# A change to a kernel

A Trainium2 kernel in raw Bass. Each change is traced through the code before it is run; then its result is given, and at the end why.

## The inputs

From the reference program:

~~~python
D_MODEL = 1024
BATCH = 1
SEQ = 1024
DEPTH = 2
N_MIXERS = 2
N_HEADS = 8
HEAD_DIM = 64
V_DIM = 2 * HEAD_DIM
Q_BLOCK = 128
ROPE_THETA = 10000.0
CONV_WIDTH = 3
D_FF = 2816
RMS_EPS = 1e-5
N_ATTN_LAYERS = (DEPTH + N_MIXERS - 1) // N_MIXERS
N_CONV_LAYERS = (DEPTH + N_MIXERS - 2) // N_MIXERS
kernel_name = 'hybrid_diffattn_shortconv_encoder'
_drawn_inputs = setup_inputs
def setup_inputs(seed: int = 0) -> dict:
    key = jax.random.key(seed)
    ks = jax.random.split(key, 24)
    def nrm(k, shape, scale):
        return jax.random.normal(k, shape, dtype=jnp.float32) * scale
    NA, NC, L = N_ATTN_LAYERS, N_CONV_LAYERS, DEPTH
    x = nrm(ks[0], (BATCH, SEQ, D_MODEL), 1.0)
    positions = jnp.broadcast_to(jnp.arange(SEQ, dtype=jnp.int32), (BATCH, SEQ))
    return {
        'x': x,
        'positions': positions,
        'attn_norm_g': 1.0 + nrm(ks[1], (NA, D_MODEL), 0.02),
        'attn_w_qkv': nrm(ks[2], (NA, D_MODEL, 3 * D_MODEL), D_MODEL ** -0.5),
        'attn_lambda_q1': nrm(ks[3], (NA, HEAD_DIM), 0.1),
        'attn_lambda_k1': nrm(ks[4], (NA, HEAD_DIM), 0.1),
        'attn_lambda_q2': nrm(ks[5], (NA, HEAD_DIM), 0.1),
        'attn_lambda_k2': nrm(ks[6], (NA, HEAD_DIM), 0.1),
        'attn_subln_g': 1.0 + nrm(ks[7], (NA, V_DIM), 0.02),
        'attn_w_o': nrm(ks[8], (NA, D_MODEL, D_MODEL), D_MODEL ** -0.5),
        'conv_norm_g': 1.0 + nrm(ks[9], (NC, D_MODEL), 0.02),
        'conv_w_in': nrm(ks[10], (NC, D_MODEL, 3 * D_MODEL), D_MODEL ** -0.5),
        'conv_w': nrm(ks[11], (NC, CONV_WIDTH, D_MODEL), CONV_WIDTH ** -0.5),
        'conv_w_out': nrm(ks[12], (NC, D_MODEL, D_MODEL), D_MODEL ** -0.5),
        'ffn_norm_g': 1.0 + nrm(ks[13], (L, D_MODEL), 0.02),
        'ffn_w_up': nrm(ks[14], (L, D_MODEL, 2 * D_FF), D_MODEL ** -0.5),
        'ffn_conv_w': nrm(ks[15], (L, CONV_WIDTH, 2 * D_FF), CONV_WIDTH ** -0.5),
        'ffn_conv_b': nrm(ks[16], (L, 2 * D_FF), 0.02),
        'ffn_w_down': nrm(ks[17], (L, D_FF, D_MODEL), D_FF ** -0.5),
        'final_norm_g': 1.0 + nrm(ks[18], (D_MODEL,), 0.02),
    }
def setup_inputs(seed=0):
    import zlib
    import numpy as np
    out = dict(_drawn_inputs(seed))
    spreads = {}
    factors = {'attn_lambda_q2': 35.789,
     'attn_subln_g': 2.86,
     'conv_norm_g': 2.721,
     'ffn_norm_g': 2.842,
     'ffn_conv_b': 2.929,
     'final_norm_g': 8.422}
    for name, (base, spread) in spreads.items():
        noise = np.random.default_rng([zlib.crc32(name.encode()), seed]).standard_normal(out[name].shape)
        drawn = base * np.exp(spread * noise) if base else spread * noise
        out[name] = __import__('jax').numpy.asarray(drawn.astype(out[name].dtype))
    for name, factor in factors.items():
        out[name] = (out[name] * factor).astype(out[name].dtype)
    return out
~~~

## The kernel

This version passes the check below. Parts that the changes do not touch are left out, as marked.

~~~python
from contextlib import ExitStack
import numpy as np
import concourse.bass as bass
from concourse import mybir
F32 = mybir.dt.float32
F32R = mybir.dt.float32r
I32 = mybir.dt.int32
ALU = mybir.AluOpType
ACT = mybir.ActivationFunctionType
AX_X = mybir.AxisListType.X
P = 128
D = 1024
S = 1024
KT = D // P
HALF = 512
# ... lines 16 to 18 left out
HEADS = 8
HD = 64
VD = 2 * HD
QT = S // P
EPS = 1e-5
THETA = 10000.0
LAMBDA_INIT = 0.2
# ... lines 26 to 31 left out
C_CONV = C_FFN + 2 * FT * 2 * 4
C_SUBG = C_CONV + KT * 3
N_PARAM = C_SUBG + 1
C_FREQ, C_SIGN, C_IDENT, C_EPSI = 0, 1, 2, 2 + P
N_CONST = 2 + 2 * P
T_QKV = 0
T_WO = T_QKV + 3 * HEADS
# ... lines 39 to 43 left out
def wait(eng, sem, value):
    if isinstance(value, int) and value <= 0:
        return
    eng.wait_ge(sem, value)
def build(nc, x_in, positions, weights, params_in, consts_in, lams_in, out):
    ctx = ExitStack()
    with ctx:
        def sb(name, shape, dt=F32, stack=ctx):
            return stack.enter_context(nc.sbuf_tensor(name, shape, dt))
        def sem(name):
            return ctx.enter_context(nc.semaphore(name))
        q_dram = nc.dram_tensor("q_scratch", (HEADS, P, S), F32, kind="Internal").ap()
        k_dram = nc.dram_tensor("k_scratch", (HEADS, P, S), F32, kind="Internal").ap()
        v_dram = nc.dram_tensor("v_scratch", (HEADS, P, S), F32, kind="Internal").ap()
        X = sb("X", [P, KT, S])
        XGh = sb("XGh", [P, KT, S], F32R)
        XGl = sb("XGl", [P, KT, S], F32R)
        Wraw = sb("Wraw", [P, 2, 1024])
        Wh = sb("Wh", [P, 2, 1024], F32R)
        Wl = sb("Wl", [P, 2, 1024], F32R)
        R = sb("R", [P, S])
        acc = sb("acc", [P, S])
        sq = sb("sq", [P, 2, S])
        cu = sb("cu", [P, S + 2])
        par = sb("par", [P, N_PARAM])
        con = sb("con", [P, N_CONST])
        ones = sb("ones", [P, P])
        lam = sb("lam", [P, 8])
# ... lines 72 to 76 left out
        with ExitStack() as one:
            Yh = sb("Yh", [P, KT, S], F32R, one)
            Yl = sb("Yl", [P, KT, S], F32R, one)
        with ExitStack() as two:
            Hh = sb("Hh", [P, 2, S], F32R, two)
            Hl = sb("Hl", [P, 2, S], F32R, two)
# ... lines 83 to 86 left out
        PS = ctx.enter_context(nc.psum_tensor("PS", [P, 4096], F32))
        ident = con[:, C_IDENT:C_IDENT + P]
        raws = (rawg, rawv)
        cos_r, sin_r, rot_a, rot_b, q_res, k_res, v_res, vt_res = (X[:, t, :] for t in range(KT))
# ... lines 91 to 98 stand in the diff
        ot3 = sq[:, 0:1, 6 * P:8 * P]
        dg = cu[:, 0:QT * P]
        lams = cu[:, 0:4 * HD]
        def slot(s):
            return PS[:, s * 1024:(s + 1) * 1024]
        def gcol(norm, kt):
            return par[:, C_NORM + norm * KT + kt:C_NORM + norm * KT + kt + 1]
        w_in = [sem("w_in0"), sem("w_in1")]
# ... lines 107 to 112 stand in the diff
        N = [dict(x=sem(f"n{n}_x_final"), hi=sem(f"n{n}_hi"), lo=sem(f"n{n}_lo"), sq=sem(f"n{n}_sq"),
                  used=sem(f"n{n}_sq_used"), sum=sem(f"n{n}_sum"), root=sem(f"n{n}_root"), r=sem(f"n{n}_r"))
             for n in range(5)]
        final_out = sem("final_out")
        qkv_done, v_out, rot_read, rot_sum = sem("qkv_done"), sem("v_out"), sem("rot_read"), sem("rot_sum")
        vt_done, vt_out, q_out, k_out = sem("vt_done"), sem("vt_out"), sem("q_out"), sem("k_out")
        q_st, k_st, v_st = sem("q_stored"), sem("k_stored"), sem("v_stored")
        tab, sin_done = sem("rotary_tables"), sem("sin_done")
        lam_sum, lam_exp, lam_done = sem("lam_sum"), sem("lam_exp"), sem("lam_done")
        land_in = [sem(f"landed{r}") for r in range(5)]
        kh_made, kl_made, qh_made, ql_made = sem("kh_made"), sem("kl_made"), sem("qh_made"), sem("ql_made")
        vh_made, vl_made = sem("vh_made"), sem("vl_made")
        s_done, mx_done, nb_done, e_done = sem("s_done"), sem("mx_done"), sem("nb_done"), sem("e_done")
# ... lines 126 to 131 stand in the diff
        dense_done = [sem("dense0_done"), sem("dense1_done")]
        c_done, c_free, cu_made, ct_mid, ct_made = (sem("conv_mm_done"), sem("conv_mm_free"), sem("cu_made"),
                                                    sem("ct_mid"), sem("ct_made"))
        cy_made, cyh, cyl, c_pad = sem("cy_made"), sem("cyh_made"), sem("cyl_made"), sem("conv_pad")
        F = [{k: sem(f"f{l}_{k}") for k in ("done", "free", "mid", "tap", "conv", "silu", "h", "hh", "hl", "pad")}
             for l in range(2)]
        block = ctx.enter_context(nc.Block())
        def load_tile(eng, n, s):
            wait(eng, w_lo, n - 1)
            eng.dma_start(Wraw[:, s, :], weights[bass.ds(n, 1)].rearrange("a p n -> p (a n)")).then_inc(w_in[s], 16)
# ... lines 142 to 145 left out
        def split_lo(pool, n, s):
            pool.wait_ge(w_hi, n + 1)
            pool.tensor_tensor(Wl[:, s, :], Wraw[:, s, :], Wh[:, s, :].bitcast(F32), ALU.subtract).then_inc(w_lo, 1)
        def products(pe, ps, wh, wl, mh, ml, first, last):
            for w, m, begin in ((wh, mh, first), (wh, ml, False), (wl, mh, False)):
                for h in range(2):
                    ins = pe.matmul(ps[:, h * HALF:(h + 1) * HALF], w, m[:, h * HALF:(h + 1) * HALF],
                                    start=begin, stop=last and w is wl)
            return ins
        def full_job(pe, n, s, ps_slot, mh, ml, done, ready=None):
            pe.wait_ge(w_lo, n + 1)
            for kt in range(KT):
# ... lines 158 to 161 left out
                ins = products(pe, slot(ps_slot), Wh[:, s, c], Wl[:, s, c], mh[:, kt, :], ml[:, kt, :],
                               kt == 0, kt == KT - 1)
            ins.then_inc(done, 1)
        def square_sum(pe, n):
            pe.wait_ge(N[n]["used"], KT)
            for h in range(2):
                ins = pe.matmul(slot(3)[:, h * HALF:(h + 1) * HALF], ones[:, :], acc[:, h * HALF:(h + 1) * HALF],
# ... lines 169 to 186 left out
        def norm_sum(pool, n, kt):
            pool.wait_ge(N[n]["sq"], kt + 1)
            if kt == 0:
                ins = pool.tensor_copy(acc[:, :], sq[:, 0, :])
            else:
                pool.wait_ge(N[n]["used"], kt)
                ins = pool.tensor_tensor(acc[:, :], acc[:, :], sq[:, kt % 2, :], ALU.add)
            ins.then_inc(N[n]["used"], 1)
        def norm_root(act, n):
            act.wait_ge(N[n]["sum"], 1)
            act.activation(sq[:, 0, :], slot(3), ACT.Sqrt, bias=epsb[:, 0:1], scale=1.0 / D).then_inc(N[n]["root"], 1)
        def norm_r(dve, n):
            dve.wait_ge(N[n]["root"], 1)
            dve.reciprocal(R[:, :], sq[:, 0, :]).then_inc(N[n]["r"], 1)
# ... lines 201 to 207 stand in the diff
            return (not first or q >= 0) and (not tail or q < QT)
        def on(q, first, tail):
# ... lines 210 to 221 stand in the diff
        def up_tile(g, j, first):
            return j if first else 4 + (g - 1) * 6 + (0, 3, 4, 5)[j]
        def down_job(g, m, final):
            return 4 + g * 12 + m + (0 if final else 1)
        def down_tile(g, d, final):
            return 4 + g * 6 + d + (0 if final else 1)
        @block.sync
        def _(sp):
            sp.dma_start(X[:, 0, :], x_in[0]).then_inc(x_in_sem[0], 16)
# ... lines 231 to 274 stand in the diff
            with sp.Fori(T_WO // 2 + 1, T_END // 2) as pair:
                load_tile(sp, pair * 2, 0)
                load_tile(sp, pair * 2 + 1, 1)
            for kt in range(KT):
                sp.wait_ge(final_out, kt + 1)
                sp.dma_start(out[kt], X[:, kt, :]).then_inc(stored, 16)
            sp.wait_ge(stored, 16 * KT)
        @block.tensor
        def _(pe):
            def v_transpose(h):
                pe.wait_ge(v_out, h + 1)
                wait(pe, vt_out, h)
                for t in range(KT):
                    ins = pe.transpose(slot(3)[:, t * P:(t + 1) * P], v_res[:, t * P:(t + 1) * P], ident)
                ins.then_inc(vt_done, 1)
            def qkv_pair(pair, first):
                for a in range(2):
                    h = pair * 2 + a
                    n = pair * 6 + a * 3
                    wait(pe, v_out, h)
                    full_job(pe, n, a, 0, XGh, XGl, qkv_done,
                             (N[0]["hi"], N[0]["lo"]) if first and a == 0 else None)
                    if first and a == 0:
                        square_sum(pe, 0)
                    wait(pe, rot_read, 2 * h - 1)
                    full_job(pe, n + 1, (a + 1) % 2, 1, XGh, XGl, qkv_done)
                    if first and a == 0:
                        pe.wait_ge(N[0]["root"], 1)
                    v_transpose(h)
                    wait(pe, rot_read, 2 * h)
                    full_job(pe, n + 2, a, 2, XGh, XGl, qkv_done)
            pe.wait_ge(ones_set, 1)
            pe.wait_ge(small_in, 48)
# ... lines 308 to 324 stand in the diff
                wait(pe, al_made, i)
                for t in range(KT):
                    ins = pe.transpose(slot(2)[:, t * P:(t + 1) * P], P1[q % 4][:, t * P:(t + 1) * P], ident)
                ins.then_inc(t_done, 1)
            def values(h, u, quarter, part):
                b = quarter % 2
# ... lines 331 to 345 stand in the diff
                wait(pe, ln_done, u)
                pe.matmul(slot(3)[:, HALF:HALF + 2 * P], ones[:, :], osq, start=True, stop=False)
                for t in range(2):
                    b = 2 * quarter + t
# ... lines 350 to 359 stand in the diff
                    subln_sum(h * 4 + (ii - 6) // 2, (ii - 6) // 2 % 4)
                if on(ii - 4, first, tail):
                    values(h, h * 4 + (ii - 4) // 2, (ii - 4) // 2 % 4, 0)
                if on(ii - 5, first, tail):
                    values(h, h * 4 + (ii - 5) // 2, (ii - 5) // 2 % 4, 1)
            pe.wait_ge(v_out, HEADS)
            pe.wait_ge(rot_read, 2 * HEADS)
            pe.wait_ge(vt_out, HEADS)
# ... lines 368 to 377 left out
            pe.wait_ge(yh_made, 4 * HEADS)
            pe.wait_ge(yl_made, 4 * HEADS)
            dense(0, T_WO)
            def ffn(l, base, norm):
                f = F[l]
                def up(g, j, first=False):
                    if not first:
# ... lines 385 to 391 stand in the diff
                        d, s = m // 4, (m // 4 + (0 if final else 1)) % 2
                        if m % 4 == 0:
                            pe.wait_ge(w_lo, base + down_tile(g, d, final) + 1)
                        ps = (m + (0 if final else 1)) % 4
                        if final and m >= 4:
# ... lines 397 to 403 stand in the diff
                        ins.then_inc(f["done"], 1)
                pe.wait_ge(N[norm]["x"], KT - 1)
                up(0, 0, True)
# ... lines 407 to 409 left out
                pe.wait_ge(N[norm]["root"], 1)
# ... lines 411 to 437 left out
        def _(act):
# ... lines 439 to 447 left out
            def qkv_pair(pair, first):
                for a in range(2):
                    h = pair * 2 + a
                    for j in range(3):
                        c = 3 * a + j
                        split_hi(act, pair * 3 + (c + 2) // 2, c % 2, qkv_done, pair * 6 + c + 1)
                        if first and c == 0:
                            norm_root(act, 0)
# ... lines 456 to 483 stand in the diff
                                   scale=SCALE, accum_out=rsum[:, 0, ii:ii + 1]).then_inc(e_done, 1)
                    act.wait_ge(nb_done, 2 * i + 2)
                    wait(act, t_done, i - 3)
                    act.activation(P1[ii % 4], slot(1), ACT.Exp, bias=nb[:, 2 * (ii % 2) + 1:2 * (ii % 2) + 2],
                                   scale=SCALE, accum_out=rsum[:, 1, ii:ii + 1]).then_inc(e_done, 1)
                if lagged(ii - 2, first, tail):
                    q = (ii - 2) % QT
                    act.wait_ge(t_done, i - 1)
                    if q % 2 == 0:
                        wait(act, pv_done, h * 4 + (ii - 2) // 2 - 1)
                    act.activation(Ah[q // 2 % 2][:, :, q % 2 * P:(q % 2 + 1) * P],
                                   slot(2).rearrange("p (t n) -> p t n", n=P), ACT.Copy).then_inc(ah_made, 1)
                if on(ii - 6, first, tail):
                    u = h * 4 + (ii - 6) // 2
                    act.wait_ge(ss_done, u + 1)
                    act.activation(z, slot(3)[:, HALF:HALF + 2 * P], ACT.Ln, scale=1.0 / VD).then_inc(ln_done, 1)
                    act.wait_ge(ln_done, u + 1)
                    act.activation(z, z, ACT.Exp, scale=-0.5).then_inc(z_done, 1)
                if on(ii - 5, first, tail):
                    u = h * 4 + (ii - 5) // 2
                    act.wait_ge(pv_done, u + 1)
                    wait(act, o_scaled, u)
                    act.activation(osb, slot(3)[:, 0:2 * P], ACT.Copy).then_inc(o_copied, 1)
                    wait(act, ss_done, u)
                    act.activation(osq, slot(3)[:, 0:2 * P], ACT.Square).then_inc(o_sq, 1)
                if on(ii - 8, first, tail):
                    u, uq = h * 4 + (ii - 8) // 2, (ii - 8) // 2
# ... lines 511 to 520 stand in the diff
                for kt in range(KT):
                    w_hi_static(base + kt + 2, dense_done[d], kt + 1)
                    norm_act(act, norm, kt)
            dense(0, T_WO, 1)
            def ffn(l, base, norm):
# ... lines 526 to 528 left out
                def up(g, j, first):
# ... lines 530 to 536 left out
                    if kind == 0:
                        wait(act, f["h"], 2 * g + ht)
                        dst = Tg[:, :]
                    else:
                        wait(act, f["hl"], 2 * g + ht - 1)
                        dst = Tv[:, ht, :]
# ... lines 543 to 583 left out
        def _(dve):
            dve.memset(epsb[:, :], EPS)
            dve.memset(ones[:, :], 1.0).then_inc(ones_set, 1)
            dve.wait_ge(small_in, 48)
            for kt in range(KT):
                norm_lo(dve, 0, kt)
# ... lines 590 to 595 stand in the diff
            tabled(2, dve.tensor_scalar(k_, ang, 1.0 / (2.0 * np.pi), MAGIC, ALU.mult, ALU.add))
            tabled(3, dve.tensor_scalar(k_, k_, -MAGIC, None, ALU.add))
            for t in range(3):
                tabled(4 + t, dve.scalar_tensor_tensor(out=ang, in0=k_, scalar=-TWO_PI[t], in1=ang,
                                                       op0=ALU.mult, op1=ALU.add))
            tabled(7, dve.tensor_scalar(k_, ang, float(np.pi / 2), -2.0 * np.pi, ALU.is_gt, ALU.mult))
            tabled(8, dve.scalar_tensor_tensor(out=k_, in0=ang, scalar=float(np.pi / 2), in1=k_,
                                               op0=ALU.add, op1=ALU.add))
            tabled(9, dve.tensor_scalar(k_, k_, PI_IN, -PI_IN, ALU.min, ALU.max))
# ... lines 605 to 610 stand in the diff
            def rotate(n_done, n_rot, ps_slot, res, out_sem, h, st_sem, before, count):
                dve.wait_ge(qkv_done, n_done)
                wait(dve, before, count)
                dve.tensor_tensor(rot_a, slot(ps_slot), cos_r, ALU.mult).then_inc(rot_sum, 1)
                for q in range(4):
                    o, i = slice(32 * q, 32 * q + 32), slice(32 * (q ^ 1), 32 * (q ^ 1) + 32)
                    ins = dve.tensor_tensor(rot_b[o], slot(ps_slot)[i], sin_r[o], ALU.mult)
                ins.then_inc(rot_read, 1)
                dve.wait_ge(rot_sum, n_rot)
                dve.wait_ge(rot_read, n_rot)
                wait(dve, st_sem, h * 16)
                dve.tensor_tensor(res, rot_a, rot_b, ALU.add).then_inc(out_sem, 1)
            def qkv_head(h):
                dve.wait_ge(qkv_done, 3 * h + 1)
                wait(dve, vt_done, h)
# ... lines 626 to 655 stand in the diff
                        dve.reduce_max(mx[:, b:b + 1], slot(c), axis=AX_X).then_inc(mx_done, 1)
                        dve.wait_ge(mx_done, 2 * i + c + 1)
                        dve.tensor_scalar(nb[:, b:b + 1], mx[:, b:b + 1], -SCALE, None, ALU.mult).then_inc(nb_done, 1)
                if lagged(ii - 1, first, tail):
# ... lines 660 to 663 left out
                    wait(dve, a_done, i - 1)
                    dve.scalar_tensor_tensor(out=coef[:, 1:2], in0=rsum[:, 0, q:q + 1], scalar=lam[:, 4:5],
                                             in1=coef[:, 0:1], op0=ALU.mult, op1=ALU.mult).then_inc(co_done, 1)
                    dve.wait_ge(co_done, 2 * i)
                    dve.scalar_tensor_tensor(out=P1[q % 4], in0=P1[q % 4], scalar=coef[:, 1:2],
                                             in1=P0[q % 2], op0=ALU.mult, op1=ALU.add).then_inc(a_done, 1)
                if on(ii - 9, first, tail):
                    u, uq = h * 4 + (ii - 9) // 2, (ii - 9) // 2
                    dve.wait_ge(yh_made, u + 1)
                    dst = bass.ds(h + uq // 4, 1), slice(uq % 4 * 2 * P, (uq % 4 + 1) * 2 * P)
                    dve.scalar_tensor_tensor(out=Yl[:, dst[0], dst[1]], in0=ot3, scalar=lam[:, 5:6],
                                             in1=Yh[:, dst[0], dst[1]].bitcast(F32), op0=ALU.mult, op1=ALU.subtract
                                             ).then_inc(yl_made, 1)
                if on(ii - 7, first, tail):
                    u = h * 4 + (ii - 7) // 2
# ... lines 679 to 693 stand in the diff
                dve.tensor_tensor(X[:, kt, :], slot(ps_slot), X[:, kt, :], ALU.add).then_inc(N[norm]["x"], 1)
                if norm < 4 and kt:
                    norm_lo(dve, norm, kt - 1)
# ... lines 697 to 701 left out
            def ffn(l, norm):
                f = F[l]
                for t in (rawg, rawv):
                    dve.memset(t[:, 0:1], 0.0)
                    ins = dve.memset(t[:, S + 1:S + 2], 0.0)
# ... lines 707 to 709 left out
                def up(g, j, first):
# ... lines 711 to 713 left out
                    dve.tensor_tensor(raw[:, 1:S + 1], slot(j), R[:, :], ALU.mult).then_inc(f["free"], 1)
# ... lines 715 to 734 left out
                        dve.tensor_tensor(X[:, m, :], slot((m + 1) % 4), X[:, m, :], ALU.add).then_inc(f["free"], 1)
# ... lines 736 to 776 left out
            for kt in range(KT):
                dve.scalar_tensor_tensor(out=X[:, kt, :], in0=X[:, kt, :], scalar=gcol(4, kt), in1=R[:, :],
                                         op0=ALU.mult, op1=ALU.mult).then_inc(final_out, 1)
        @block.gpsimd
        def _(pool):
            norm_sum(pool, 0, 0)
            split_lo(pool, 0, 0)
# ... lines 784 to 799 stand in the diff
                    wait(pool, dg_done, i - 1)
# ... lines 801 to 809 stand in the diff
                    split_lo(pool, base + kt + 2, kt % 2)
                    norm_sum(pool, norm, kt)
            def ffn(base, norm):
                with pool.Fori((base + 2) // 2, (base + 2 * FT + 2 * GROUPS) // 2) as pair:
# ... lines 814 to 832 left out
def _ffn_tiles(w_up, w_down):
    up, down = _up_tiles(w_up), _down_tiles(w_down)
# ... lines 835 to 858 left out
    lams = np.concatenate([a["attn_lambda_q1"][0], a["attn_lambda_k1"][0], a["attn_lambda_q2"][0],
                           a["attn_lambda_k2"][0]])
# ... lines 861 to 864 left out
    ins = {
        "x_tiles": a["x"][0].T.reshape(KT, P, S), "positions": a["positions"][0], "weights": weights,
        "params": params, "consts": consts, "lams": lams,
    }
# ... lines 869 to 877 left out
~~~

## The check

Each version is built for the chip and then run in the instruction-level simulator with its race detector on. The run must end, and the outputs must be finite and agree with the reference within bounds. A version can fail by a data race, a semaphore race, a deadlock, NaN or inf, wrong values, a read of memory that it has not written, or a refusal by the build. The simulator fills memory that was never written with NaN and refuses most reads of bytes that still belong to an earlier tile.

## Change 1, to the kernel above

~~~diff
--- before.py
+++ after.py
@@ -91,8 +91,17 @@
         P0 = [X[:, 0, :], X[:, 1, :]]
         P1 = [X[:, 2, :], X[:, 3, :], R[:, :], sq[:, 1, :]]
         land = [X[:, 4 + r, :] for r in range(4)] + [acc[:, :]]
-        Kh, Kl, Qs = ([XGh[:, 2 * t + c, :] for c in range(2)] for t in range(3))
-        Vh, Vl = XGh[:, 6, :], XGh[:, 7, :]
+        Kh = [[Yh[:, 6 + c, :] for c in range(2)], [XGh[:, c, :] for c in range(2)]]
+        Kl = [[Yl[:, 6 + c, :] for c in range(2)], [XGh[:, 2 + c, :] for c in range(2)]]
+        Q_later, Q_first = [XGh[:, 4, :], XGh[:, 5, :]], [Yh[:, 5, :], Yl[:, 5, :]]
+        V = [XGh[:, 6, :], XGh[:, 7, :]]
+        land_first = [sq[:, 0, :], sq[:, 1, :]]
+        def is_first(h):
+            return isinstance(h, int) and h == 0
+        def is_last(h):
+            return isinstance(h, int) and h == HEADS - 1
+        def Q_of(h):
+            return Q_first if is_first(h) else Q_later
         Ah = [XGl[:, 2 * b:2 * b + 2, :].rearrange("p a (t n) -> p (a t) n", n=2 * P) for b in range(2)]
         Al = [XGl[:, 4 + 2 * b:6 + 2 * b, :].rearrange("p a (t n) -> p (a t) n", n=2 * P) for b in range(2)]
         osq, osb, z, ot = (sq[:, 0, t * 2 * P:(t + 1) * 2 * P] for t in range(4))
@@ -107,6 +116,7 @@
         w_hi, w_lo = sem("w_hi"), sem("w_lo")
         x_in_sem = [sem(f"x_in{k}") for k in range(KT)]
         x_again = [sem(f"x_again{k}") for k in range(2)]
+        first_in = [sem("k_first"), sem("q_first"), sem("v_first")]
         small_in, ones_set, pos_in = sem("small_in"), sem("ones_set"), sem("pos_in")
         lam_ch = sem("lam_ch")
         stored = sem("stored")
@@ -126,6 +136,7 @@
         co_done, a_done, t_done = sem("coef_done"), sem("a_done"), sem("t_done")
         ah_made, al_made = sem("ah_made"), sem("al_made")
         s0sq_done, dg_done = sem("s0sq_done"), sem("dg_done")
+        pv_half = sem("pv_half")
         pv_done, o_copied, o_sq, ss_done = sem("pv_done"), sem("o_copied"), sem("o_squared"), sem("ss_done")
         ln_done, z_done, o_scaled = sem("ln_done"), sem("z_done"), sem("o_scaled")
         yh_made, yl_made = sem("yh_made"), sem("yl_made")
@@ -201,7 +212,7 @@
             dve.wait_ge(N[n]["r"], 1)
         def ffn_col(l, g, ht, kind, c):
             k = C_FFN + ((l * FT + ht) * 2 + kind) * 4 + c
-            return par[:, k:k + 1] if isinstance(g, int) and g == 0 else par[:, bass.ds(g * 16 + k, 1)]
+            return par[:, k:k + 1] if is_first(g) else par[:, bass.ds(g * 16 + k, 1)]
         def conv_col(ft, c):
             return par[:, bass.ds(ft * 3 + (C_CONV + c), 1)]
         def lagged(q, first, tail):
@@ -210,12 +221,15 @@
             return q % 2 == 0 and lagged(q, first, tail)
         def run_steps(eng, step, last):
             for ii in range(QT):
-                step(0, ii, first=True)
-            with eng.Fori(1, HEADS) as h:
-                for ii in range(QT):
-                    step(h, ii)
+                step(0, ii, first=True, parity=0)
+            with eng.Fori(0, HEADS // 2 - 1) as pair:
+                for a in range(2):
+                    for ii in range(QT):
+                        step(pair * 2 + (1 + a), ii, parity=1 - a)
+            for ii in range(QT):
+                step(HEADS - 1, ii, parity=1)
             for ii in range(QT, last + 1):
-                step(HEADS - 1, ii, tail=True)
+                step(HEADS - 1, ii, tail=True, parity=1)
         LAST = GROUPS - 1
         def up_job(g, j, first):
             return j if first else 4 + (g - 1) * 12 + (0, 9, 10, 11)[j]
@@ -231,44 +245,71 @@
             sp.dma_start(par[:, :], params_in).then_inc(small_in, 16)
             sp.dma_start(con[:, :], consts_in).then_inc(small_in, 16)
             load_tile(sp, 0, 0)
+            sp.dma_start(lams, lams_in.partition_broadcast(P)).then_inc(small_in, 16)
             for kt in range(1, KT):
                 sp.dma_start(X[:, kt, :], x_in[kt]).then_inc(x_in_sem[kt], 16)
             load_tile(sp, 1, 1)
-            sp.dma_start(lams, lams_in.partition_broadcast(P)).then_inc(small_in, 16)
             sp.wait_ge(N[0]["lo"], KT)
             sp.wait_ge(N[0]["used"], KT)
             sp.dma_start(rot_a.bitcast(I32), positions.partition_broadcast(P)).then_inc(pos_in, 16)
-            with sp.Fori(0, HEADS // 2) as pair:
+            def whole(dram, h):
+                return dram[bass.ds(h, 1)].rearrange("a p n -> p (a n)")
+            def load_part(dst, dram, h, c, landed):
+                for half in range(2):
+                    sp.dma_start(dst[half * HD:(half + 1) * HD, :],
+                                 dram[bass.ds(h, 1), c * HD:(c + 1) * HD, :].rearrange("a p n -> p (a n)")
+                                 ).then_inc(landed, 16)
+            def qkv_head(h, a):
+                n = h * 3
+                load_tile(sp, n + 2, a % 2)
+                load_tile(sp, n + 3, (a + 1) % 2)
+                sp.wait_ge(q_out, h + 1)
+                sp.dma_start(whole(q_dram, h), q_res).then_inc(q_st, 16)
+                load_tile(sp, n + 4, a % 2)
+                sp.wait_ge(vt_out, h + 1)
+                sp.dma_start(whole(v_dram, h), vt_res).then_inc(v_st, 16)
+                sp.wait_ge(k_out, h + 1)
+                sp.dma_start(whole(k_dram, h), k_res).then_inc(k_st, 16)
+            for a in range(2):
+                qkv_head(a, a)
+            sp.wait_ge(N[0]["r"], 1)
+            sp.wait_ge(k_st, 16)
+            for c in range(2):
+                load_part(land_first[c], k_dram, 0, c, first_in[0])
+            sp.wait_ge(v_st, 16)
+            sp.dma_start(land[4], whole(v_dram, 0)).then_inc(first_in[2], 16)
+            for a in range(2):
+                qkv_head(2 + a, a)
+            sp.wait_ge(kl_made, 2)
+            sp.wait_ge(q_st, 16)
+            for c in range(2):
+                load_part(land_first[c], q_dram, 0, c, first_in[1])
+            with sp.Fori(2, HEADS // 2) as pair:
                 for a in range(2):
-                    h = pair * 2 + a
-                    n = pair * 6 + a * 3
-                    load_tile(sp, n + 2, a % 2)
-                    load_tile(sp, n + 3, (a + 1) % 2)
-                    sp.wait_ge(q_out, h + 1)
-                    sp.dma_start(q_dram[bass.ds(h, 1)].rearrange("a p n -> p (a n)"), q_res).then_inc(q_st, 16)
-                    load_tile(sp, n + 4, a % 2)
-                    sp.wait_ge(vt_out, h + 1)
-                    sp.dma_start(v_dram[bass.ds(h, 1)].rearrange("a p n -> p (a n)"), vt_res).then_inc(v_st, 16)
-                    sp.wait_ge(k_out, h + 1)
-                    sp.dma_start(k_dram[bass.ds(h, 1)].rearrange("a p n -> p (a n)"), k_res).then_inc(k_st, 16)
+                    qkv_head(pair * 2 + a, a)
+            sp.wait_ge(k_st, 16 * HEADS)
             sp.wait_ge(q_st, 16 * HEADS)
-            sp.wait_ge(k_st, 16 * HEADS)
             sp.wait_ge(v_st, 16 * HEADS)
-            def load_head(h):
+            def load_k(h):
                 for c in range(2):
-                    for r, dram, made in ((c, k_dram, kl_made), (2 + c, q_dram, ql_made)):
-                        wait(sp, made, 2 * h + c - 1)
-                        for half in range(2):
-                            sp.dma_start(X[half * HD:(half + 1) * HD, 4 + r, :],
-                                         dram[bass.ds(h, 1), c * HD:(c + 1) * HD, :].rearrange("a p n -> p (a n)")
-                                         ).then_inc(land_in[r], 16)
-                wait(sp, vl_made, h)
-                sp.dma_start(land[4], v_dram[bass.ds(h, 1)].rearrange("a p n -> p (a n)")).then_inc(land_in[4], 16)
-            load_head(0)
-            with sp.Fori(1, HEADS) as h:
-                load_head(h)
+                    sp.wait_ge(kl_made, 2 * h + c - 1)
+                    load_part(land[c], k_dram, h, c, land_in[c])
+            def load_q(h):
+                for c in range(2):
+                    sp.wait_ge(ql_made, 4 * h + c - 1)
+                    load_part(land[2 + c], q_dram, h, c, land_in[2 + c])
+            def load_v(h):
+                sp.wait_ge(vl_made, 2 * h)
+                sp.dma_start(land[4], whole(v_dram, h)).then_inc(land_in[4], 16)
+            load_k(1)
+            load_q(1)
+            load_v(1)
+            with sp.Fori(2, HEADS) as h:
+                load_k(h)
+                load_q(h)
+                load_v(h)
             sp.wait_ge(kl_made, 2 * HEADS)
-            sp.wait_ge(ql_made, 2 * HEADS)
+            sp.wait_ge(ql_made, 4 * HEADS)
             sp.dma_start(X[:, 4:8, :], x_in[4:8].rearrange("k p n -> p k n")).then_inc(x_again[1], 16)
             sp.wait_ge(t_done, HEADS * QT)
             sp.dma_start(X[:, 0:4, :], x_in[0:4].rearrange("k p n -> p k n")).then_inc(x_again[0], 16)
@@ -308,17 +349,18 @@
             qkv_pair(0, True)
             with pe.Fori(1, HEADS // 2) as pair:
                 qkv_pair(pair, False)
-            def scores(h, i, q):
+            def scores(h, i, q, parity):
                 for c in range(2):
                     if q == 0:
                         pe.wait_ge(kl_made, 2 * h + c + 1)
-                        pe.wait_ge(ql_made, 2 * h + c + 1)
+                    if q % 4 == 0:
+                        pe.wait_ge(ql_made, 4 * h + q // 2 + c + 1)
                     wait(pe, e_done, 2 * i + c - 1)
                     for half in range(2):
                         cols = slice(half * HALF, (half + 1) * HALF)
-                        qs = Qs[c][:, q * P:(q + 1) * P]
-                        pe.matmul(slot(c)[:, cols], qs, Kh[c][:, cols], start=True, stop=False)
-                        ins = pe.matmul(slot(c)[:, cols], qs, Kl[c][:, cols], start=False, stop=True)
+                        qs = Q_of(h)[c][:, q * P:(q + 1) * P]
+                        pe.matmul(slot(c)[:, cols], qs, Kh[parity][c][:, cols], start=True, stop=False)
+                        ins = pe.matmul(slot(c)[:, cols], qs, Kl[parity][c][:, cols], start=False, stop=True)
                     ins.then_inc(s_done, 1)
             def transposes(i, q):
                 pe.wait_ge(a_done, i + 1)
@@ -331,15 +373,14 @@
                 if part == 0:
                     pe.wait_ge(al_made, 2 * u + 2)
                     wait(pe, o_sq, u)
-                    if quarter == 0:
-                        pe.wait_ge(vl_made, h + 1)
+                if quarter == 0:
+                    pe.wait_ge(vl_made, 2 * h + part + 1)
                 for t in range(4 * part, 4 * part + 4):
                     c = slice(t * P, (t + 1) * P)
                     for w, m in ((0, Ah[b]), (0, Al[b]), (1, Ah[b])):
                         first, last = t == 0 and w == 0 and m is Ah[b], t == KT - 1 and w == 1
-                        ins = pe.matmul(slot(3)[:, 0:2 * P], (Vh, Vl)[w][:, c], m[:, t, :], start=first, stop=last)
-                if part == 1:
-                    ins.then_inc(pv_done, 1)
+                        ins = pe.matmul(slot(3)[:, 0:2 * P], V[w][:, c], m[:, t, :], start=first, stop=last)
+                ins.then_inc((pv_half, pv_done)[part], 1)
             def subln_sum(u, quarter):
                 pe.wait_ge(o_sq, u + 1)
                 pe.wait_ge(dg_done, 2 * u + 2)
@@ -350,10 +391,10 @@
                     ins = pe.matmul(slot(3)[:, HALF + t * P:HALF + (t + 1) * P], ones[:, :],
                                     dg[:, b * P:(b + 1) * P], start=False, stop=t == 1)
                 ins.then_inc(ss_done, 1)
-            def step(h, ii, first=False, tail=False):
+            def step(h, ii, first=False, tail=False, parity=0):
                 i = h * QT + ii
                 if not tail:
-                    scores(h, i, ii)
+                    scores(h, i, ii, parity)
                 if lagged(ii - 2, first, tail):
                     transposes(i - 2, (ii - 2) % QT)
                 if on(ii - 6, first, tail):
@@ -385,7 +426,17 @@
                         pe.wait_ge(f["free"], up_job(g, j, first) - 3)
                     full_job(pe, up_tile(g, j, first) + base, j % 2, j, XGh, XGl, f["done"],
                              (N[norm]["hi"], N[norm]["lo"]) if first and j == 0 else None)
+                def last_down_ahead():
+                    pe.wait_ge(f["hh"], 2 * LAST + 1)
+                    pe.wait_ge(f["hl"], 2 * LAST + 1)
+                    pe.wait_ge(w_lo, base + down_tile(LAST, 0, True) + 1)
+                    for m in range(4):
+                        pe.wait_ge(f["free"], down_job(LAST, m, True) - 3)
+                        c = slice(2 * m * P, (2 * m + 1) * P)
+                        products(pe, slot(m), Wh[:, 0, c], Wl[:, 0, c], Hh[:, 0, :], Hl[:, 0, :], True, False)
                 def down(g, final=False):
+                    if final:
+                        last_down_ahead()
                     pe.wait_ge(f["hh"], 2 * g + 2)
                     pe.wait_ge(f["hl"], 2 * g + 2)
                     for m in range(KT):
@@ -397,7 +448,7 @@
                             pe.wait_ge(N[norm + 1]["x"], m - 3)
                         else:
                             pe.wait_ge(f["free"], down_job(g, m, final) - 3)
-                        for k in range(2):
+                        for k in ((1,) if final and m < 4 else (0, 1)):
                             c = slice((2 * (m % 4) + k) * P, (2 * (m % 4) + k + 1) * P)
                             ins = products(pe, slot(ps), Wh[:, s, c], Wl[:, s, c], Hh[:, k, :], Hl[:, k, :],
                                            k == 0, k == 1)
@@ -456,28 +507,44 @@
                             act.wait_ge(tab, 10)
                             act.activation(sin_r, sin_r, ACT.Sin).then_inc(sin_done, 1)
                             act.activation(cos_r, cos_r, ACT.Sin).then_inc(sin_done, 1)
+                            act.wait_ge(lam_sum, 4)
+                            act.activation(lam[:, 2:4], lam[:, 0:2], ACT.Exp).then_inc(lam_exp, 1)
                         if j == 1:
                             act.wait_ge(vt_done, h + 1)
                             wait(act, v_st, h * 16)
                             act.activation(vt_res, slot(3), ACT.Copy).then_inc(vt_out, 1)
-            qkv_pair(0, True)
-            with act.Fori(1, HEADS // 2) as pair:
-                qkv_pair(pair, False)
+            for pair in range(HEADS // 2):
+                qkv_pair(pair, pair == 0)
+                if pair == 1:
+                    for c in range(2):
+                        act.wait_ge(first_in[0], 64)
+                        act.activation(Kh[0][c], land_first[c], ACT.Copy).then_inc(kh_made, 1)
+                if pair == 2:
+                    act.wait_ge(first_in[1], 64)
+                    for part in range(2):
+                        for c in range(2):
+                            cols = slice(part * HALF, (part + 1) * HALF)
+                            act.activation(Q_first[c][:, cols], land_first[c][:, cols], ACT.Copy).then_inc(qh_made, 1)
             act.preload_act_table_set("natural_log_exp_and_others")
-            act.wait_ge(lam_sum, 4)
-            act.activation(lam[:, 2:4], lam[:, 0:2], ACT.Exp).then_inc(lam_exp, 1)
-            def head_start(h):
-                for c in range(2):
-                    wait(act, s_done, h * 2 * QT + c - 1)
-                    act.wait_ge(land_in[c], 32 * (h + 1))
-                    act.activation(Kh[c], land[c], ACT.Copy).then_inc(kh_made, 1)
-                    act.wait_ge(land_in[2 + c], 32 * (h + 1))
-                    act.activation(Qs[c], land[2 + c], ACT.Copy).then_inc(qh_made, 1)
-            def step(h, ii, first=False, tail=False):
+            def k_hi(h, parity, c):
+                if not (isinstance(h, int) and h == 1):
+                    act.wait_ge(s_done, 16 * (h - 1))
+                act.wait_ge(land_in[c], 32 * h)
+                act.activation(Kh[parity][c], land[c], ACT.Copy).then_inc(kh_made, 1)
+            def q_hi(h, c, part):
+                cols = slice(part * HALF, (part + 1) * HALF)
+                if not (isinstance(h, int) and h == 1):
+                    act.wait_ge(s_done, 16 * h + c + 8 * part - 9)
+                act.wait_ge(land_in[2 + c], 32 * h)
+                act.activation(Q_later[c][:, cols], land[2 + c][:, cols], ACT.Copy).then_inc(qh_made, 1)
+            def v_hi(h, part):
+                cols = slice(part * HALF, (part + 1) * HALF)
+                wait(act, (pv_half, pv_done)[part], 4 * h)
+                act.wait_ge(*((first_in[2], 16) if is_first(h) else (land_in[4], 16 * h)))
+                act.activation(V[0][:, cols], land[4][:, cols], ACT.Copy).then_inc(vh_made, 1)
+            def step(h, ii, first=False, tail=False, parity=0):
                 i = h * QT + ii
                 if not tail:
-                    if ii == 0:
-                        head_start(h)
                     act.wait_ge(nb_done, 2 * i + 1)
                     wait(act, a_done, i - 1)
                     act.activation(P0[ii % 2], slot(0), ACT.Exp, bias=nb[:, 2 * (ii % 2):2 * (ii % 2) + 1],
@@ -511,10 +578,16 @@
                     act.wait_ge(o_scaled, u + 1)
                     act.activation(Yh[:, bass.ds(h + uq // 4, 1), uq % 4 * 2 * P:(uq % 4 + 1) * 2 * P], ot3, ACT.Copy,
                                    scale=lam[:, 5:6]).then_inc(yh_made, 1)
-                if not tail and ii == 3:
-                    wait(act, pv_done, 4 * h)
-                    act.wait_ge(land_in[4], 16 * (h + 1))
-                    act.activation(Vh, land[4], ACT.Copy).then_inc(vh_made, 1)
+                if tail:
+                    return
+                if ii in (3, 4):
+                    v_hi(h, ii - 3)
+                if ii in (0, 1) and not first:
+                    q_hi(h, ii, 1)
+                if ii in (1, 2) and not is_last(h):
+                    k_hi(h + 1, 1 - parity, ii - 1)
+                if ii in (4, 5) and not is_last(h):
+                    q_hi(h + 1, ii - 4, 0)
             act.wait_ge(lam_done, 2)
             run_steps(act, step, 14)
             def dense(d, base, norm):
@@ -590,6 +663,14 @@
             def tabled(count, ins):
                 ins.then_inc(tab, 1)
                 dve.wait_ge(tab, count)
+            for c in range(2):
+                pr = cu[:, 4 * HD + c * HD:4 * HD + (c + 1) * HD]
+                dve.tensor_tensor(pr, lams[:, 2 * c * HD:(2 * c + 1) * HD], lams[:, (2 * c + 1) * HD:(2 * c + 2) * HD],
+                                  ALU.mult).then_inc(lam_sum, 1)
+                dve.wait_ge(lam_sum, 2 * c + 1)
+                dve.reduce_sum(lam[:, c:c + 1], pr, axis=AX_X).then_inc(lam_sum, 1)
+            dve.tensor_scalar(lam[:, 5:6], par[:, C_SUBG:C_SUBG + 1], 1.0 - LAMBDA_INIT, None, ALU.mult
+                              ).then_inc(lam_done, 1)
             dve.wait_ge(pos_in, 16)
             ang, k_ = sin_r, cos_r
             tabled(1, dve.tensor_scalar(ang, rot_a.bitcast(I32), con[:, C_FREQ:C_FREQ + 1], None, ALU.mult))
@@ -605,6 +686,9 @@
             tabled(10, dve.tensor_scalar(ang, ang, PI_IN, -PI_IN, ALU.min, ALU.max))
             norm_r(dve, 0)
             dve.wait_ge(sin_done, 2)
+            dve.wait_ge(lam_exp, 1)
+            dve.scalar_tensor_tensor(out=lam[:, 4:5], in0=lam[:, 3:4], scalar=-LAMBDA_INIT, in1=lam[:, 2:3],
+                                     op0=ALU.add, op1=ALU.subtract).then_inc(lam_done, 1)
             tabled(11, dve.tensor_tensor(cos_r, cos_r, R[:, :], ALU.mult))
             tabled(12, dve.scalar_tensor_tensor(out=sin_r, in0=sin_r, scalar=con[:, C_SIGN:C_SIGN + 1], in1=R[:, :],
                                                 op0=ALU.mult, op1=ALU.mult))
@@ -626,30 +710,23 @@
                 dve.tensor_tensor(v_res, slot(0), R[:, :], ALU.mult).then_inc(v_out, 1)
                 rotate(3 * h + 2, 2 * h + 1, 1, q_res, q_out, h, q_st, k_out, h)
                 rotate(3 * h + 3, 2 * h + 2, 2, k_res, k_out, h, k_st, q_out, h + 1)
+            def q_lo(h, c, part, src):
+                up, cols = slice(HD, P), slice(part * HALF, (part + 1) * HALF)
+                dve.wait_ge(qh_made, 4 * h + 2 * part + c + 1)
+                dst = Q_of(h)[c][up, cols]
+                dve.tensor_tensor(dst, src[c][up, cols], dst.bitcast(F32), ALU.subtract).then_inc(ql_made, 1)
             qkv_head(0)
-            with dve.Fori(1, HEADS) as h:
+            with dve.Fori(1, 6) as h:
                 qkv_head(h)
-            for c in range(2):
-                pr = cu[:, 4 * HD + c * HD:4 * HD + (c + 1) * HD]
-                dve.tensor_tensor(pr, lams[:, 2 * c * HD:(2 * c + 1) * HD], lams[:, (2 * c + 1) * HD:(2 * c + 2) * HD],
-                                  ALU.mult).then_inc(lam_sum, 1)
-                dve.wait_ge(lam_sum, 2 * c + 1)
-                dve.reduce_sum(lam[:, c:c + 1], pr, axis=AX_X).then_inc(lam_sum, 1)
-            dve.tensor_scalar(lam[:, 5:6], par[:, C_SUBG:C_SUBG + 1], 1.0 - LAMBDA_INIT, None, ALU.mult
-                              ).then_inc(lam_done, 1)
-            dve.wait_ge(lam_exp, 1)
-            dve.scalar_tensor_tensor(out=lam[:, 4:5], in0=lam[:, 3:4], scalar=-LAMBDA_INIT, in1=lam[:, 2:3],
-                                     op0=ALU.add, op1=ALU.subtract).then_inc(lam_done, 1)
+            for part in range(2):
+                for c in range(2):
+                    q_lo(0, c, part, land_first)
+            with dve.Fori(6, HEADS) as h:
+                qkv_head(h)
             dve.wait_ge(lam_done, 2)
-            def step(h, ii, first=False, tail=False):
+            def step(h, ii, first=False, tail=False, parity=0):
                 i = h * QT + ii
                 if not tail:
-                    if ii == 0:
-                        for c in range(2):
-                            dve.wait_ge(qh_made, 2 * h + c + 1)
-                            up = slice(HD, P)
-                            dve.tensor_tensor(Qs[c][up], land[2 + c][up], Qs[c][up].bitcast(F32), ALU.subtract
-                                              ).then_inc(ql_made, 1)
                     for c in range(2):
                         b = 2 * (ii % 2) + c
                         dve.wait_ge(s_done, 2 * i + c + 1)
@@ -679,15 +756,16 @@
                     dve.wait_ge(z_done, u + 1)
                     wait(dve, yl_made, u)
                     dve.tensor_tensor(ot, osb, z, ALU.mult).then_inc(o_scaled, 1)
-                if not tail and ii == 3:
-                    dve.wait_ge(vh_made, h + 1)
-                    dve.tensor_tensor(Vl, land[4], Vh.bitcast(F32), ALU.subtract).then_inc(vl_made, 1)
                 if lagged(ii - 2, first, tail):
                     q = (ii - 2) % QT
                     cols = slice(q % 2 * P, (q % 2 + 1) * P)
                     dve.wait_ge(ah_made, i - 1)
                     dve.tensor_tensor(Al[q // 2 % 2][:, :, cols], slot(2).rearrange("p (t n) -> p t n", n=P),
                                       Ah[q // 2 % 2][:, :, cols].bitcast(F32), ALU.subtract).then_inc(al_made, 1)
+                if ii in (0, 1) and not first and not tail:
+                    q_lo(h, ii, 1, land[2:4])
+                if ii in (4, 5) and not is_last(h):
+                    q_lo(h + 1, ii - 4, 0, land[2:4])
             run_steps(dve, step, 15)
             def add_and_norm(kt, ps_slot, done, jobs, norm):
                 dve.wait_ge(done, jobs)
@@ -784,16 +862,24 @@
             for kt in range(1, KT):
                 norm_sum(pool, 0, kt)
             split_lo(pool, 1, 1)
-            with pool.Fori(1, T_WO // 2 + 1) as pair:
-                for a in range(2):
-                    split_lo(pool, pair * 2 + a, a)
+            def k_lo(h, parity, c, src):
+                pool.wait_ge(kh_made, 2 * h + c + 1)
+                pool.tensor_tensor(Kl[parity][c], src[c], Kh[parity][c].bitcast(F32), ALU.subtract).then_inc(kl_made, 1)
+            def v_lo(h, part):
+                cols = slice(part * HALF, (part + 1) * HALF)
+                pool.wait_ge(vh_made, 2 * h + part + 1)
+                pool.tensor_tensor(V[1][:, cols], land[4][:, cols], V[0][:, cols].bitcast(F32), ALU.subtract
+                                   ).then_inc(vl_made, 1)
+            for begin, end in ((1, 7), (7, T_WO // 2 + 1)):
+                with pool.Fori(begin, end) as pair:
+                    for a in range(2):
+                        split_lo(pool, pair * 2 + a, a)
+                for c in range(2):
+                    if begin == 1:
+                        k_lo(0, 0, c, land_first)
             pool.wait_ge(lam_done, 2)
-            def step(h, ii, first=False, tail=False):
+            def step(h, ii, first=False, tail=False, parity=0):
                 i = h * QT + ii
-                if not tail and ii == 0:
-                    for c in range(2):
-                        pool.wait_ge(kh_made, 2 * h + c + 1)
-                        pool.tensor_tensor(Kl[c], land[c], Kh[c].bitcast(F32), ALU.subtract).then_inc(kl_made, 1)
                 if lagged(ii - 1, first, tail):
                     q = (ii - 1) % QT
                     pool.wait_ge(e_done, 2 * i - 1)
@@ -801,9 +887,15 @@
                     pool.tensor_tensor(coef[:, 2:3], rsum[:, 0, q:q + 1], rsum[:, 0, q:q + 1], ALU.mult
                                        ).then_inc(s0sq_done, 1)
                     pool.wait_ge(s0sq_done, i)
-                    wait(pool, ss_done, (h - 1) * 4 + (ii - 1) // 2 + 1)
+                    wait(pool, ss_done, h * 4 + (ii - 9) // 2 + 2)
                     pool.tensor_tensor(dg[:, q * P:(q + 1) * P], con[:, C_EPSI:C_EPSI + P],
                                        coef[:, 2:3].to_broadcast([P, P]), ALU.mult).then_inc(dg_done, 1)
+                if tail:
+                    return
+                if ii in (3, 4):
+                    v_lo(h, ii - 3)
+                if ii in (1, 2) and not is_last(h):
+                    k_lo(h + 1, 1 - parity, ii - 1, land)
             run_steps(pool, step, 9)
             def dense(base, norm):
                 for kt in range(KT):
~~~

### Trace

1. Hunks in order.
- Aliases: `Kh`/`Kl` get two parities (Yh/Yl rows 6-7; XGh rows 0-3). `Q_first` is Yh[5], Yl[5]; `Q_later` is XGh 4-5; `V` is XGh 6-7; `land_first` is sq rows 0-1.
- Semaphores `first_in[0..2]` and `pv_half`; `ffn_col` uses `is_first`.
- `run_steps`: head 0, loop over heads 1-6, head 7, tail; parity argument.
- Sync: lams load earlier; head 0's K, V, Q loaded during QKV; `load_k/q/v` for heads 1-7.
- Tensor: parity K, half waits on Q and V, `last_down_ahead` in PSUM slots 0-3.
- Scalar: unrolled pairs, early lambda Exp, `k_hi`, `q_hi`, `v_hi` spread over steps.
- Vector: lambda early, `q_lo` pieces, head 0's Q between heads 5 and 6.
- GpSimd: `k_lo`, `v_lo`, split weight loop, a changed `ss_done` wait.

2. Parity and trips. `Fori(0, 3)` with `pair * 2 + (1 + a)` gives h = 1,2 / 3,4 / 5,6, with `parity=1 - a` = 1,0. Head 0 has 0 and head 7 has 1. `k_hi(h + 1, 1 - parity, ...)` from head 0 writes parity 1, from head 1 parity 0, from head 6 parity 1. Writer and reader agree on every head.

3. Do Yh rows collide with attention output? Head 6 reads K in Yh[6], Yh[7]. Its first output is at step(7,0): uq = -4, row 7-1 = 6. Before that, Scalar waits `nb_done, 2 * i + 1` with i=56, so s_done has reached 113 and all head 6 scores (112) are complete. Yl[6] is written by Vector at step(7,1), after its own s_done waits. Row 7 is written only in the tail, and row 5 (Q_first, head 0 only) at step(6,0). No overlap remains.

4. `land_first` on sq: the root of norm 0 lies in sq[:,0], read by `norm_r`. Sync waits `N[0]["r"]` and earlier `used` = 8, which also covers sq[:,1]. `acc` for V is read by `square_sum`, which precedes sum, root and r. The second landing waits `kl_made, 2`, and `k_lo` follows `kh_made`, so both readers of K have finished. P1[3]=sq[:,1] is next written at step(0,3), behind `nb_done` from Vector instructions queued after `q_lo`; that engine is strict FIFO.

5. Can `wait_ge(k_st, 16)` be met by increments of two stores? The Trainium skill's DMA page warns of exactly this when two DMAs in flight share a semaphore. Sync has already issued head 1's store there. But `rotate` has `wait(dve, st_sem, h * 16)` before writing k_res for h=1, and Sync waits `k_out, 2` before issuing. Head 0's full 16 therefore precedes head 1's issue. The same holds for q_st, and for v_st by `wait(act, v_st, h * 16)`. `first_in[0]` and `[1]` each take 4 x 16 and are waited at 64, the full sum.

6. Deadlock in the QKV phase? Heads 0-3 load tiles up to 3*3+4 = 13; GpSimd's first loop covers pairs 1-6, tiles 2-13, then `k_lo`. Scalar's pairs 0 and 1 split tiles 2-13 (6*pair+c+2), then copy K after `first_in[0]`, already issued after head 1. Sync waits `kl_made, 2` before tile 14, and nothing in that chain needs tile 14: the last `split_hi` waits qkv_done 12, whose weights end at tile 11. After pair 2 Scalar needs qkv_done 18 and tile 19, loaded by head 5. Vector waits qh_made only after head 5. GpSimd is then at tile 14 or beyond without waiting for Q. The chain drains.

7. K in steady state. `k_hi(h)` waits s_done 16*(h-1), which is all scores of heads 0..h-2, the previous users of that parity. For the integer h=1 the wait is skipped; XGh's QKV reads are finished because step(0,1) has passed `nb_done`, from scores issued after all QKV matmuls. Refill: `kl_made, 2*h+c-1` at h=2 is 3, 4, exactly head 1's c=0 and c=1.

8. Q halves. `q_hi` part 0 waits 16h+c-9; previous-head q=3 gives 16(h-1)+6+c+1, the same. Part 1 waits 16h+c-1, matching q=7. Head 1's part 1 comes from the loop with symbolic h and waits 15+c, which head 0 reaches. `ql_made`: order part0 c0,c1, part1 c0,c1 gives 4h+1..4h+4; Tensor waits 4h+c+1 at q=0 and 4h+c+3 at q=4. Refill waits 4h+c-1, at h=2: 7 and 8, after part 1's reads. Total 32 = `4 * HEADS`.

9. V halves. Part 0 covers chunks 0-3, and `pv_half` reaches 4h at Tensor step(h,2); `v_hi` runs at step 3. Part 1 waits pv_done 4h, reached at step 3, and runs at step 4. Tensor needs vl_made 2h+1 at step 4 and 2h+2 at step 5. Head 0's V comes from `first_in[2]`; `load_v(h)` waits vl_made 2h, so both halves of acc were read, and land_in[4] is 16h for head h.

10. Do the new waits lock the steps? Vector's `q_lo` ends step ii and waits for Scalar's `q_hi` at the end of the same step. Scalar's earlier waits in that step (nb_done, o_scaled, t_done for i-2) need only earlier Vector work in program order. `load_q(2)` needs ql 8 at step(1,1) and is used at step(1,4). Its predecessor `load_v(1)` needs vl 2, at step(0,4). `load_k(3)` sits behind `load_v(2)`, vl 4 at step(1,4), used at step(2,1). No cycle.

11. GpSimd's `ss_done` becomes 4h+(ii-1)//2-2, one more than before. Is it too late? At odd ii it asks for the sum Tensor makes at step ii-1, which needs dg_done i-5; GpSimd has already issued i-1. At h=0, ii=7 it waits 1, given at Tensor step 6. In the tail, ii=8 asks 29, also step 6. Satisfiable.

12. Lambda. small_in 48 covers par, con and lams. lam_sum counts 1..4, Exp waits 4, and lam[:,4:5] waits lam_exp. cu is reused as dg only after `lam_done, 2`. Scalar's Exp follows Sin and needs nothing behind Vector's `sin_done` wait.

13. Landing rows X[4..7] hold q_res, k_res, v_res, vt_res; Sync waits all three stores at 128 before `load_k(1)`. vt_res stored implies the transposes read v_res.

14. `last_down_ahead`. Slots m=0..3 and tile slot 0 equal the loop's ps=(m+0)%4 and s=0. It uses k=0 with start; the loop uses k=1 with `first` False and stop. The PSUM page's rule that a start clears a whole bank matters only inside one slot here: each half is its own bank, and nothing else writes it between. Free counts: job 12g+4+m, wait 12g+1+m, so m=3 needs up job 12g+3 evacuated, which Hh needs as well and which does not depend on this down. The tile stays in place because these jobs' `done` comes after the k=1 part.

15. Operands: `q_lo` uses partitions 64-127 for both inputs, the same quadrant; GpSimd touches SBUF only. `split_hi` and some FFN lines are left out; their callers agree with the counts above.

16. No fault found. The riskiest access is K for even heads in Yh[6], Yh[7], closed by `act.wait_ge(nb_done, 2 * i + 1)` at head 7 before Yh[6] is written; next is the shared k_st, closed by `wait(dve, st_sem, h * 16)`. The forecast is a pass.

Verdict before the run: it passes the check (chance of passing: 87 in 100).

### Result

The version passed the check.

## Why change 1 passed

A near version failed with a data race:

~~~text
RaceCondition: Serialization hazard (Pool instruction with Q7 core 4 reading SBUF partitions 64-79 then Pool instruction with Q7 core 0 reading SBUF partitions 64-79): the earlier instruction is Pool instruction #35 and engine Pool is only synchronized with Pool instructions through #33 when the current instruction issues; two Q7 cores both reading, or both writing, the same 16 SBUF partitions at the same time can corrupt data and hang the Pool engine (seen on trn2 hardware). Make the Pool engine wait for the earlier instruction's completion before it issues the current one.
Earlier instruction:
[cut]
~~~

From that version to this one:

~~~diff
--- before.py
+++ after.py
@@ -711,6 +711,16 @@
                 rotate(3 * h + 2, 2 * h + 1, 1, q_res, q_out, h, q_st, k_out, h)
                 rotate(3 * h + 3, 2 * h + 2, 2, k_res, k_out, h, k_st, q_out, h + 1)
+            def q_lo(h, c, part, src):
+                up, cols = slice(HD, P), slice(part * HALF, (part + 1) * HALF)
+                dve.wait_ge(qh_made, 4 * h + 2 * part + c + 1)
+                dst = Q_of(h)[c][up, cols]
+                dve.tensor_tensor(dst, src[c][up, cols], dst.bitcast(F32), ALU.subtract).then_inc(ql_made, 1)
             qkv_head(0)
-            with dve.Fori(1, HEADS) as h:
+            with dve.Fori(1, 6) as h:
+                qkv_head(h)
+            for part in range(2):
+                for c in range(2):
+                    q_lo(0, c, part, land_first)
+            with dve.Fori(6, HEADS) as h:
                 qkv_head(h)
             dve.wait_ge(lam_done, 2)
@@ -753,4 +763,8 @@
                     dve.tensor_tensor(Al[q // 2 % 2][:, :, cols], slot(2).rearrange("p (t n) -> p t n", n=P),
                                       Ah[q // 2 % 2][:, :, cols].bitcast(F32), ALU.subtract).then_inc(al_made, 1)
+                if ii in (0, 1) and not first and not tail:
+                    q_lo(h, ii, 1, land[2:4])
+                if ii in (4, 5) and not is_last(h):
+                    q_lo(h + 1, ii - 4, 0, land[2:4])
             run_steps(dve, step, 15)
             def add_and_norm(kt, ps_slot, done, jobs, norm):
@@ -852,9 +866,4 @@
                 pool.wait_ge(kh_made, 2 * h + c + 1)
                 pool.tensor_tensor(Kl[parity][c], src[c], Kh[parity][c].bitcast(F32), ALU.subtract).then_inc(kl_made, 1)
-            def q_lo(h, c, part, src):
-                up, cols = slice(HD, P), slice(part * HALF, (part + 1) * HALF)
-                pool.wait_ge(qh_made, 4 * h + 2 * part + c + 1)
-                dst = Q_of(h)[c][up, cols]
-                pool.tensor_tensor(dst, src[c][up, cols], dst.bitcast(F32), ALU.subtract).then_inc(ql_made, 1)
             def v_lo(h, part):
                 cols = slice(part * HALF, (part + 1) * HALF)
@@ -862,5 +871,5 @@
                 pool.tensor_tensor(V[1][:, cols], land[4][:, cols], V[0][:, cols].bitcast(F32), ALU.subtract
                                    ).then_inc(vl_made, 1)
-            for begin, end in ((1, 7), (7, 10), (10, T_WO // 2 + 1)):
+            for begin, end in ((1, 7), (7, T_WO // 2 + 1)):
                 with pool.Fori(begin, end) as pair:
                     for a in range(2):
@@ -869,8 +878,4 @@
                     if begin == 1:
                         k_lo(0, 0, c, land_first)
-                if begin == 7:
-                    for part in range(2):
-                        for c in range(2):
-                            q_lo(0, c, part, land_first)
             pool.wait_ge(lam_done, 2)
             def step(h, ii, first=False, tail=False, parity=0):
@@ -890,10 +895,6 @@
                 if ii in (3, 4):
                     v_lo(h, ii - 3)
-                if ii in (0, 1) and not first:
-                    q_lo(h, ii, 1, land[2:4])
                 if ii in (1, 2) and not is_last(h):
                     k_lo(h + 1, 1 - parity, ii - 1, land)
-                if ii in (4, 5) and not is_last(h):
-                    q_lo(h + 1, ii - 4, 0, land[2:4])
             run_steps(pool, step, 9)
             def dense(base, norm):
~~~

The riskiest spot is the low half of Q. `up = slice(HD, P)` makes it a 64-partition operand starting at partition 64, while the printed `k_lo`, `v_lo` and `split_lo` on GpSimd cover all 128 partitions from 0. The deciding rule comes from the message: two Q7 cores must not both read the same 16 partitions unless the Pool engine waits for the earlier instruction's completion. Cores count from the operand's start, so partitions 64-79 belong to core 4 in a full operand and to core 0 in a Q piece. The GPSIMD page adds that consecutive Pool instructions are no barrier between cores.

The near version issued `pool.tensor_tensor(dst, src[c][up, cols], ...)` after weight pairs 7 to 9 and inside the steps. Its `qh_made` wait orders it behind Scalar, not behind Pool's own last instruction: the message finds Pool synchronised through #33 while #35 is still open. The earlier instruction is likely a `split_lo`; the message was cut before naming it.

Here `dve.tensor_tensor(dst, src[c][up, cols], ...)` keeps that piece on Vector, with both inputs starting in one quadrant. The kernel before the change also did it there.

On a chip. No chip run of this version is shown, and a pass in the simulator leaves that open.

The trace in hindsight. The forecast was right, but no step met the risk the near version shows. Step 15 checked the quadrant of `q_lo` and that "GpSimd touches SBUF only"; it never compared start partitions of neighbouring Pool instructions. Steps 3 to 5 and 7 to 9 closed the aliases and counts, and these recount correctly. Step 10 is false in "Its predecessor `load_v(1)`": the load before `load_q(2)` is `load_k(2)`, which needs `kl_made` 3 and 4, reached by steps (0,1) and (0,2), so no cycle follows. In step 14, "which Hh needs as well" rests on left-out FFN lines. The pass settles, for the simulator, the doubts over deadlock and the early half of the last down projection.

To carry over. When elementwise work moves between Vector and GpSimd, compare the start partition of each Pool operand with those of the Pool instructions just before and after. If they differ, look for a wait on the earlier one's completion.
